# A change to a kernel

A Trainium2 kernel in raw Bass. Each change is traced through the code before it is run; then its result is given, and at the end why.

## The inputs

From the reference program:

~~~python
D_MODEL = 1024
BATCH = 1
SEQ = 128
DEPTH = 1
DEC_BATCH = 1
DEC_SEQ = 1024
PAST_LEN = 128
GRID_W = 64
CONV_WIDTH = D_MODEL // 2
MLSTM_HEADS = 4
MLSTM_DH = (D_MODEL // 2) // MLSTM_HEADS
MLSTM_W = MLSTM_HEADS * MLSTM_DH
MLSTM_CHUNK = 64
N_DIRS = 2
IN_COLS = 3 * CONV_WIDTH + 4 * MLSTM_W + 2 * N_DIRS * MLSTM_HEADS
PEER_HEADS = 8
PEER_DQ = 256
PEER_NKEYS = 128
PEER_N = PEER_NKEYS * PEER_NKEYS
PEER_TOPK = 16
PEER_BLOCK = 128
EPS = 1e-6
kernel_name = 'hymba_shortconv_bimlstm_peer_dit_step'
_drawn_inputs = setup_inputs
def setup_inputs(seed: int = 0) -> dict:
    key = jax.random.key(seed)
    ks = jax.random.split(key, 24)
    nrm = jax.random.normal
    D = D_MODEL
    f = jnp.float32
    return {
        'x_prompt': nrm(ks[0], (BATCH, SEQ, D), f),
        'x_sample': nrm(ks[1], (DEC_BATCH, DEC_SEQ, D), f),
        'state_C': 0.5 * nrm(ks[2], (DEC_BATCH, DEPTH, N_DIRS, MLSTM_HEADS, MLSTM_DH, MLSTM_DH), f),
        'state_n': 0.5 * nrm(ks[3], (DEC_BATCH, DEPTH, N_DIRS, MLSTM_HEADS, MLSTM_DH), f),
        'state_m': nrm(ks[4], (DEC_BATCH, DEPTH, N_DIRS, MLSTM_HEADS), f),
        'c': nrm(ks[5], (DEC_BATCH, D), f),
        'c_ctx': nrm(ks[6], (D,), f),
        'w_ada': 0.5 * D ** -0.5 * nrm(ks[7], (DEPTH, D, 6 * D), f),
        'b_ada': 0.01 * nrm(ks[8], (DEPTH, 6 * D), f),
        'g_norm1': 1.0 + 0.01 * nrm(ks[9], (DEPTH, D), f),
        'w_in': D ** -0.5 * nrm(ks[10], (DEPTH, D, IN_COLS), f),
        'b_igate': 0.1 * nrm(ks[11], (DEPTH, N_DIRS, MLSTM_HEADS), f),
        'b_fgate': 3.0 + 0.1 * nrm(ks[12], (DEPTH, N_DIRS, MLSTM_HEADS), f),
        'conv_w': 3.0 ** -0.5 * nrm(ks[13], (DEPTH, 3, CONV_WIDTH), f),
        'conv_b': 0.01 * nrm(ks[14], (DEPTH, CONV_WIDTH), f),
        'g_mlstm': 1.0 + 0.01 * nrm(ks[15], (DEPTH, MLSTM_HEADS, MLSTM_DH), f),
        'w_out': D ** -0.5 * nrm(ks[16], (DEPTH, D, D), f),
        'g_norm2': 1.0 + 0.01 * nrm(ks[17], (DEPTH, D), f),
        'peer_wq': D ** -0.5 * nrm(ks[18], (DEPTH, D, PEER_HEADS * PEER_DQ), f),
        'peer_k1': (PEER_DQ // 2) ** -0.5 * nrm(ks[19], (DEPTH, PEER_NKEYS, PEER_DQ // 2), f),
        'peer_k2': (PEER_DQ // 2) ** -0.5 * nrm(ks[20], (DEPTH, PEER_NKEYS, PEER_DQ // 2), f),
        'peer_u': D ** -0.5 * nrm(ks[21], (DEPTH, PEER_N, D), f),
        'peer_v': 0.3 * nrm(ks[22], (DEPTH, PEER_N, D), f),
        'g_final': 1.0 + 0.01 * nrm(ks[23], (D,), f),
    }
def setup_inputs(seed=0):
    import zlib
    import numpy as np
    out = dict(_drawn_inputs(seed))
    spreads = {}
    factors = {'state_C': 33.956,
     'state_n': 51.495,
     'state_m': 22.08,
     'g_norm1': 2.841,
     'conv_b': 44.738,
     'g_mlstm': 64.0,
     'g_norm2': 60.64,
     'g_final': 32.042}
    for name, (base, spread) in spreads.items():
        noise = np.random.default_rng([zlib.crc32(name.encode()), seed]).standard_normal(out[name].shape)
        drawn = base * np.exp(spread * noise) if base else spread * noise
        out[name] = __import__('jax').numpy.asarray(drawn.astype(out[name].dtype))
    for name, factor in factors.items():
        out[name] = (out[name] * factor).astype(out[name].dtype)
    return out
~~~

## The kernel

This version passes the check below. Parts that the changes do not touch are left out, as marked.

~~~python
from contextlib import ExitStack
import concourse.bass as bass
from concourse import mybir
ALU = mybir.AluOpType
ACT = mybir.ActivationFunctionType
F32 = mybir.dt.float32
U32 = mybir.dt.uint32
X = mybir.AxisListType.X
P = 128
D = 1024
KC = D // P
NT = 9
TOK = NT * P
BANK = 512
HEADS = 4
# ... lines 16 to 26 left out
def carry_wait(nc, t, engine):
    spot = t["carry"]
    if engine == "act":
        nc.scalar.copy(spot[:, 0:1], t["ident"][:, 0:1])
# ... lines 31 to 34 left out
def modulation_stage(nc, ctx, t, ident, hT, room, gates, g_in, started):
# ... lines 36 to 40 left out
    with ExitStack() as own:
        def sb(name, shape):
            return own.enter_context(nc.sbuf_tensor(name, shape, F32))
        def psum(name, shape):
            return own.enter_context(nc.psum_tensor(name, shape, F32))
        def sem(name):
            return ctx.enter_context(nc.semaphore(name))
# ... lines 48 to 50 left out
        xt, square, st = sb("xt", [P, NT, D]), sb("square", [P, D]), sb("st", [P, NT, 4])
        g1, gain, shift = sb("g1", [P, KC]), sb("gain", [P, KC, 2]), sb("shift", [P, KC, 2])
        diag = sb("rstd_diag", [P, NT, P])
# ... lines 54 to 57 left out
        x_in = t["x_in"] = [sem(f"x_in{i}") for i in range(NT)]
# ... lines 59 to 67 left out
        with nc.Block() as block:
            @block.sync
            def _(sp):
# ... lines 71 to 88 left out
                for i in range(2, NT):
# ... lines 90 to 100 left out
            def _(pool):
# ... lines 102 to 104 left out
                nc.gpsimd.affine_select(out=ident[:], in_=ident[:], compare_op=ALU.is_equal, fill=0.0,
                                        base=0, pattern=[[-1, P]], channel_multiplier=1).then_inc(started, 1)
            @block.scalar
            def _(act):
# ... lines 109 to 113 left out
                def evict_low(i):
                    act.wait_ge(turned, i + 1)
                    c = condition(i)
                    for k in range(HALF):
                        last = nc.scalar.activation(place(i, k), ps[i % FULL][:, k], ACT.Identity,
                                                    bias=shift[:, k, c:c + 1], scale=gain[:, k, c:c + 1])
# ... lines 120 to 123 left out
                for i in range(NT):
                    evict_low(i)
                    if i + 3 < NT:
                        root(i + 3)
            @block.tensor
            def _(pe):
# ... lines 130 to 160 left out
                for i in range(FULL, NT):
                    turn(i)
                    multiply(i + FIRST - FULL)
                for j in range(NT + FIRST - FULL, PIECES):
                    multiply(j)
            @block.vector
            def _(dve):
                def bias(j):
# ... lines 169 to 171 left out
                def scale(i):
                    dve.wait_ge(x_in[i], 16)
                    nc.vector.tensor_tensor_reduce(out=square[:], in0=xt[:, i], in1=xt[:, i], scale=1.0,
# ... lines 175 to 194 left out
                bias(0)
                bias(1)
                scale(0)
                scale(1)
                bias(2)
                bias(3)
                scale(2)
# ... lines 202 to 207 left out
                for j in range(2):
                    ks = slice(4 * j, 4 * j + 4)
                    column = ps_col[:, 2 + j, :].rearrange("p (q r) -> p q r", r=32)[:, :, 0:2]
                    nc.vector.scalar_tensor_tensor(out=gain[:, ks], in0=column, scalar=1.0,
                                                   in1=g1[:, ks].unsqueeze(2).to_broadcast([P, 4, 2]),
# ... lines 213 to 215 left out
                for i in range(NT):
                    evict_high(i)
                    if i + 3 < NT:
                        scale(i + 3)
                    if i:
                        bias(i + 3)
def mod_vector(t, cond, v):
    return t["mod"][cond, v * D:(v + 1) * D].partition_broadcast(P)
def context_stage(nc, ctx, t, ident, hT, gates, s, room):
    W = DH + 1
    HD = HEADS * DH
    NL = NT - 1
# ... lines 228 to 230 left out
    neg_u, decay, cols, masks, select = s["neg_u"], s["decay"], s["cols"], s["masks"], s["select"]
    conv, gm = s["conv"], s["gm"]
    h2 = s["ch2"]
    with ExitStack() as own:
        def sb(name, shape, dt=F32):
            return own.enter_context(nc.sbuf_tensor(name, shape, dt))
        def psum(name, shape):
            return own.enter_context(nc.psum_tensor(name, shape, F32))
        def sem(name):
            return ctx.enter_context(nc.semaphore(name))
# ... lines 241 to 249 left out
        chunks = lambda a: a.rearrange("h (c n) -> h c n", c=NT)
        cp = room[:, 11 * TOK:11 * TOK + KINDS * HD].rearrange("p (i h n) -> p i h n", i=KINDS, h=HEADS)
        ktok, sT, hsum = (sb(n, [P, HEADS, P])[:] for n in ("ctx_ktok", "ctx_sT", "ctx_hsum"))
        vtok = sb("ctx_vtok", [P, HEADS, W])[:]
        seen = vT[:].rearrange("p (d h n) -> p d h n", d=2, h=HEADS)
        kw = kT[:].rearrange("p (d h n) -> p d h n", d=2, h=HEADS)
# ... lines 256 to 258 left out
        ends, newm = sb("ends", [HEADS, 3, NT]), sb("newm", [HEADS, 2])
# ... lines 260 to 273 left out
        ps_cols = four[:, 3]
# ... lines 275 to 284 left out
        g_exp, g_turned, cols_ready, gp_taken = sem("g_exp"), sem("g_turned"), sem("cols_ready"), sem("gp_taken")
        consts, small_in, wo_in, vec_in = sem("c_consts"), sem("c_small_in"), sem("c_wo_in"), sem("c_vec_in")
        sides_done, sides_taken = sem("c_sides_done"), sem("c_sides_taken")
        spread, argued, exped = sem("c_spread"), sem("c_argued"), sem("c_exped")
        weighted, ready = sem("c_weighted"), sem("c_ready")
# ... lines 290 to 300 left out
        with nc.Block() as block:
# ... lines 302 to 337 left out
            def _(pool):
                nc.gpsimd.memset(select[:], 1.0)
                nc.gpsimd.memset(vtok[:, :, DH:W], 1.0)
                nc.gpsimd.memset(masks[:], 1.0)
                nc.gpsimd.iota(iota[:], pattern=[[1, TOPK]], base=0, channel_multiplier=0,
                               allow_small_or_imprecise_dtypes=True)
                pool.drain()
                nc.gpsimd.affine_select(out=masks[:, 0], in_=masks[:, 0], compare_op=ALU.is_ge, fill=0.0,
                                        base=0, pattern=[[1, P]], channel_multiplier=-1)
                nc.gpsimd.affine_select(out=masks[:, 1], in_=masks[:, 1], compare_op=ALU.is_ge, fill=0.0,
                                        base=0, pattern=[[-1, P]], channel_multiplier=1)
                nc.gpsimd.affine_select(out=select[:], in_=select[:], compare_op=ALU.is_equal, fill=0.0,
                                        base=0, pattern=[[-1, HEADS], [0, P]], channel_multiplier=1)
# ... lines 351 to 353 left out
            def _(pe):
# ... lines 355 to 387 left out
                def outer(d):
                    pe.wait_ge(weighted, d + 1)
                    if d:
                        pe.wait_ge(kv_taken, d)
                    for h in range(HEADS):
                        last = nc.tensor.matmul(wide(2)[:, h // 2, h % 2], kw[:, d, h], vtok[:, h], start=True,
                                                stop=True)
                    last.then_inc(kv_done, 1)
                def numerators(d):
                    pe.wait_ge(ready, d + 1)
                    pe.wait_ge(num_taken, d + 1)
                    for h in range(HEADS):
                        last = nc.tensor.matmul(wide(0)[:, h // 2, h % 2], seen[:, d, h], vtok[:, h], start=True,
# ... lines 401 to 405 left out
                for d in range(2):
                    for kind, src in enumerate((gmb, em)):
                        for c in range(NT):
                            at = ((d * 2 + kind) * NT + c) * HEADS
                            last = nc.tensor.transpose(ps_cols[:, at:at + HEADS], src[d][:, c * P:(c + 1) * P],
# ... lines 411 to 419 left out
                pe.wait_ge(cols_ready, 1)
# ... lines 421 to 473 left out
            def _(act):
                def gate_exps(d):
                    act.wait_ge(g_args, d + 1)
                    nc.scalar.activation(decay[:, d], decay[:, d], ACT.Exp)
                    nc.scalar.activation(em[d], em[d], ACT.Exp).then_inc(g_exp, 1)
                def take_head(n):
# ... lines 480 to 482 left out
                    nc.scalar.copy(cp[:, 0:3, h, :], src[:, 0:3])
                    nc.scalar.activation(cp[:, Q, h, :], src[:, Q], ACT.Copy, scale=float(DH) ** -0.5)
                    nc.scalar.copy(cp[:, K:OG + 1, h, :], src[:, K:OG + 1]).then_inc(head_taken, 1)
                act.wait_ge(g_forget, 1)
                for func, scale, bias in ((ACT.Abs, 1.0, 0.0), (ACT.Exp, -1.0, 0.0), (ACT.Ln, 1.0, 1.0)):
                    for d in range(2):
                        nc.scalar.activation(lg[d], gf[d] if func == ACT.Abs else lg[d], func, scale=scale, bias=bias)
                    act.drain()
                nc.scalar.copy(t["carry"][:, 0:1], ident[:, 0:1]).then_inc(g_log, 1)
                take_head(0)
                take_head(1)
                gate_exps(0)
                gate_exps(1)
                take_head(2)
                take_head(3)
                for b, out in ((0, ktok), (1, vtok[:, :, 0:DH]), (2, sT)):
                    act.wait_ge(sides_done, b + 1)
                    nc.scalar.copy(out, heads(b)).then_inc(sides_taken, 1)
# ... lines 501 to 508 stand in the diff
                act.drain()
                nc.scalar.activation(cp[:, OG], cp[:, OG], ACT.Sigmoid)
                for d in range(2):
                    act.wait_ge(kv_done, d + 1)
                    nc.scalar.copy(pairs(new[:, d]), wide(2)).then_inc(kv_taken, 1)
                act.wait_ge(h_meansq, 1)
                nc.scalar.activation(den[:, 1, :], den[:, 0, :], ACT.Sqrt).then_inc(h_rooted, 1)
                act.wait_ge(meansq, 1)
                nc.scalar.activation(st[:, 2:3], st[:, 1:2], ACT.Sqrt).then_inc(rooted, 1)
                act.wait_ge(turned, 1)
                nc.scalar.copy(h2T[:], four[:, 2:4].rearrange("p b (k n) -> p (b k) n", n=P)).then_inc(h2T_ready, 1)
                def take_query(h):
                    act.wait_ge(q_done, h + 1)
                    if h >= 2:
                        act.wait_ge(s_done, h - 1)
                    nc.scalar.copy(qs[:, h % 2], four[:, h % 2, 0:2 * P].rearrange("p (s n) -> p s n", s=2))\
                        .then_inc(q_copied, 1)
                def take_scores(h):
# ... lines 527 to 529 left out
                    nc.scalar.copy(sc[:], four[:, 2 + h % 2, 0:2 * P].rearrange("p (s n) -> p s n", s=2))\
                        .then_inc(s_copied, 1)
                def soften(h):
                    act.wait_ge(chosen, h + 1)
                    nc.scalar.activation(ex[:, h], best[:], ACT.Exp, bias=neg_best[:],
                                         accum_out=z[:, h:h + 1]).then_inc(softened, 1)
                take_query(0)
                for h in range(PH):
# ... lines 538 to 540 left out
                    if h == 4:
                        act.wait_ge(first_done, 2)
                        nc.scalar.copy(vT[:], pp[1][:]).then_inc(first_taken, 1)
                    if h == 6:
                        act.wait_ge(first_done, 3)
                        nc.scalar.copy(kT[:], pp[0][:]).then_inc(first_taken, 1)
# ... lines 547 to 550 left out
            def _(dve):
# ... lines 552 to 567 left out
                for d in range(2):
                    nc.vector.scalar_tensor_tensor(out=gf[d], in0=gf[d], scalar=0.0, in1=lg[d], op0=ALU.min,
                                                   op1=ALU.subtract)
                dve.drain()
                for d in range(2):
                    run = (lambda a: a) if d == 0 else (lambda a: a[:, ::-1])
                    end = P - 1 if d == 0 else 0
# ... lines 575 to 577 left out
                    nc.vector.tensor_tensor(gmb[d], gi[d], bsum, ALU.subtract)
# ... lines 579 to 583 left out
                    nc.vector.tensor_copy(ends[:, 0], chunks(top)[:, :, end])
                    nc.vector.tensor_copy(ends[:, 1], chunks(bsum)[:, :, end])
                    first = 1 if d == 0 else NT - 1
# ... lines 587 to 590 left out
                    src = slice(1, NT - 1) if d == 0 else slice(NT - 1, 1, -1)
                    dst = slice(2, NT) if d == 0 else slice(NT - 2, 0, -1)
# ... lines 593 to 595 left out
                    before = ends[:, 2, :].unsqueeze(2).to_broadcast([HEADS, NT, P])
# ... lines 597 to 599 left out
                    nc.vector.tensor_tensor(chunks(decay[:, d]), before, chunks(top), ALU.subtract)
                    dve.drain()
                    nc.vector.tensor_tensor(em[d], neg_u[:, d], bsum, ALU.subtract).then_inc(g_args, 1)
# ... lines 603 to 606 left out
                wide_tap = lambda j, n: tap(j).to_broadcast([P, HEADS, n])
                u, y = cp[:, XG], cp[:, CG]
                nc.vector.tensor_tensor(u, cp[:, CG], cp[:, XG], ALU.mult)
                dve.drain()
                nc.vector.tensor_tensor(y, u, wide_tap(1, P), ALU.mult)
                dve.drain()
                nc.vector.tensor_tensor(y, y, wide_tap(3, P), ALU.add)
                for j, to, frm in ((0, slice(1, None), slice(0, -1)), (2, slice(0, -1), slice(1, None))):
                    nc.vector.tensor_tensor(tmp[:, :, 0:P - 1], u[:, :, frm], wide_tap(j, P - 1), ALU.mult)
                    dve.drain()
                    nc.vector.tensor_tensor(y[:, :, to], y[:, :, to], tmp[:, :, 0:P - 1], ALU.add)
                    dve.drain()
                nc.vector.tensor_tensor(cat[:, 0:HEADS], cp[:, BG], y, ALU.mult)
                dve.wait_ge(consts, 1)
                dve.wait_ge(cols_ready, 1)
                for d in range(2):
# ... lines 623 to 629 stand in the diff
                dve.wait_ge(sides_taken, 3)
                for d in range(2):
                    end = P - 1 if d == 0 else 0
                    dve.wait_ge(exped, d + 1)
                    nc.vector.tensor_tensor(kw[:, d], ktok, seen[:, d, :, end:end + 1].to_broadcast([P, HEADS, P]),
                                            ALU.mult).then_inc(weighted, 1)
                    dve.drain()
                    nc.vector.tensor_tensor(seen[:, d], seen[:, d],
                                            masks[:, d, :].unsqueeze(1).to_broadcast([P, HEADS, P]), ALU.mult)
                    dve.drain()
                    nc.vector.tensor_tensor(seen[:, d], seen[:, d], sT, ALU.mult).then_inc(ready, 1)
                for d in range(2):
                    dve.wait_ge(num_done, d + 1)
                    two = lambda a: a.rearrange("p (b h) -> p b h", b=2)
                    tail = wide(0)[:, :, :, DH]
# ... lines 645 to 649 left out
                    nc.vector.tensor_tensor(den[:, 0, :], den[:, 0, :], cols[:, d, 1, 0, :], ALU.max)
# ... lines 651 to 653 left out
                    r = two(den[:, 1, :]).unsqueeze(3).to_broadcast([P, 2, 2, P])
# ... lines 655 to 668 left out
                nc.vector.tensor_tensor(hsum, hsum, den[:, 0, :].unsqueeze(2).to_broadcast([P, HEADS, P]), ALU.mult)\
                    .then_inc(h_ready, 1)
                dve.wait_ge(h_turned, 1)
                nc.vector.tensor_tensor(tmp[:], heads(2), gm[:].unsqueeze(2).to_broadcast([P, HEADS, P]), ALU.mult)
# ... lines 673 to 683 left out
                nc.vector.tensor_tensor_reduce(out=h2[:], in0=x1, in1=x1, scale=1.0, scalar=0.0,
# ... lines 685 to 694 left out
                for h in range(PH):
# ... lines 696 to 712 left out
                    nc.vector.tensor_tensor(cand.rearrange("p (a b) -> p a b", a=TOPK),
                                            val[:, 0, :].unsqueeze(2).to_broadcast([P, TOPK, TOPK]),
                                            val[:, 1, :].unsqueeze(1).to_broadcast([P, TOPK, TOPK]), ALU.add)
# ... lines 716 to 733 left out
                    nc.vector.tensor_tensor(onehot, iota[:].unsqueeze(1).to_broadcast([P, 2 * TOPK, TOPK]),
                                            flat.unsqueeze(2).to_broadcast([P, 2 * TOPK, TOPK]), ALU.is_equal)
                    dve.drain()
                    by_side = onehot.rearrange("p (s k) j -> p s k j", s=2)
                    nc.vector.tensor_tensor(by_side, by_side,
                                            ind[:].unsqueeze(2).to_broadcast([P, 2, TOPK, TOPK]), ALU.mult)
# ... lines 740 to 750 left out
BODY = ["ktok", "og", "vtok", "s", "u0", "a0", "cg", "kv0", "xg", "num0", "u1", "a1", "k", "kv1", "bg",
        "num1", "q", "v", "hT"]
NJ = len(BODY)
PROJ = {"cg": CG, "xg": XG, "bg": BG, "q": Q, "k": K, "v": V, "og": OG}
def region_of(name):
    return BODY.index(name) % 2
def left_out(h, name, region=None):
    if h < HEADS - 1:
        return 0
    return sum(BODY.index(x) < BODY.index(name) and region in (None, region_of(x)) for x in HANDED_ON)
def job_done(h, name):
    return h * NJ + (BODY.index(name) + 1 - left_out(h, name))
def region_free(h, name):
    r, j = region_of(name), BODY.index(name)
    before = sum(region_of(x) == r for x in BODY[:j])
    return r, h * sum(region_of(x) == r for x in BODY) + (1 + before - left_out(h, name, r))
def evicted(h, name):
    r, value = region_free(h, name)
    return r, value + 1
# ... lines 770 to 776 stand in the diff
            return own.enter_context(nc.sbuf_tensor(name, shape, F32))
        def sem(name):
            return ctx.enter_context(nc.semaphore(name))
        w, qT, kT, vT = s["w"], s["qT"], s["kT"], s["vT"]
        neg_u, decay, cols, masks, select = s["neg_u"], s["decay"], s["cols"], s["masks"], s["select"]
        conv, gm, ring = s["conv"], s["gm"], cx["ring"]
        by_tile = lambda a: a.rearrange("p (c n) -> p c n", c=NL)
# ... lines 784 to 789 stand in the diff
        y = sb("y", [P, NL * P])
        dec = sb("dec", [P, NL])
        den = sb("den", [P, 2, NL])
        mixed = sb("mixed_rows", [P, 2, NL * P])
        dot, gelu, wt, rz = sb("c_dot", [P, PH * TOPK]), sb("c_gelu", [P, PH * TOPK]), cx["wt"], sb("c_rz", [P, PH])
        acc = cx["acc"]
        region = [own.enter_context(nc.psum_tensor(f"region{r}", [P, 3 * BANK], F32)) for r in range(2)]
        w_in = s["w_in"]
        RS = cx["slots"]
        PICKS = PH * TOPK
        V_PICKS = sum(map(sum, BESIDE)) - PICKS
# ... lines 801 to 807 stand in the diff
        combined = sem("combined")
        mixed_out = [sem("conv_out"), sem("mlstm_out")]
        def wait_evicted(eng, h, name):
            r, value = evicted(h, name)
            eng.wait_ge(free[r], value)
        def reg(name):
            return region[region_of(name)]
        def toks(name):
            return reg(name)[:, 0:NL * P]
        def tiles(name):
            return reg(name)[:, 0:NL * P].rearrange("p (c n) -> p c n", c=NL)
        def wide(name):
            return reg(name)[:].rearrange("p (b n) -> p b n", b=3)[:, :, 0:3 * W].rearrange(
                "p b (c n) -> p b c n", c=3)
        def wide_at(name, c):
            return reg(name)[:, (c // 3) * BANK + (c % 3) * W:(c // 3) * BANK + (c % 3 + 1) * W]
        with nc.Block() as block:
            @block.sync
            def _(sp):
                def load_w(h, name):
                    sp.dma_start(w[:, PROJ[name]], t["w_in"][h, PROJ[name]]).then_inc(w_in[PROJ[name]], 16)
                def store_mixed(h, g, name):
                    wait_evicted(sp, h, name)
                    sp.dma_start(t["cat"][:, :, g * HEADS + h, :].rearrange("n p c -> p n c"),
                                 mixed[:, g].rearrange("p (n c) -> p n c", n=NL)).then_inc(mixed_out[g], 16)
# ... lines 833 to 835 left out
                for h in range(HEADS):
                    for name in BODY:
                        to = h + (2 if name in HANDED_ON else 1)
                        if name in PROJ and to < HEADS and not (name in HANDED_ON and h == HEADS - 1):
                            sp.wait_ge(jobs_done, job_done(h, name))
# ... lines 841 to 843 left out
                        if name == "num0":
                            sp.wait_ge(jobs_done, job_done(h, "num0"))
                            sp.dma_start(states[:, NL - 1], t["state"][1, h]).then_inc(state_in[1], 16)
                        elif name == "num1" and h < HEADS - 1:
                            sp.wait_ge(jobs_done, job_done(h, "num1"))
                            sp.dma_start(states[:, 0], t["state"][0, h + 1]).then_inc(state_in[0], 16)
                        elif name == "bg" and h == HEADS - 1:
                            sp.wait_ge(jobs_done, job_done(h, "bg"))
                            for a in range(2):
                                sp.dma_start(wo[:, :, a * BANK:(a + 1) * BANK],
                                             t["w_out"][:, :, a * BANK:(a + 1) * BANK]).then_inc(wo_in[a], 16)
                            sp.dma_start(gfin, t["g_final"].partition_broadcast(P)).then_inc(wo_in[1], 16)
                for d in range(2):
                    sp.wait_ge(mixed_out[d], 16 + 16 * HEADS)
            @block.gpsimd
            def _(pool):
                for r in range(2):
                    nc.gpsimd.memset(t["junk"][:, r:r + 1], 1.0).then_inc(free[r], 1)
                nc.gpsimd.memset(vtok[:, :, DH:W], 1.0)
# ... lines 863 to 869 stand in the diff
                    nc.gpsimd.indirect_dma_start(
                        out=ring[:, k % RS, :], out_offset=None, in_=t["uv_rows"],
                        in_offset=bass.IndirectOffsetOnAxis(ap=s["cexpert"][:, side, pick:pick + 1], axis=0),
                    ).then_inc(c_rows_in[k % RS], 16)
            @block.tensor
            def _(pe):
                def project(name, head, free_at):
                    pe.wait_ge(w_in[PROJ[name]], 16 * (HEADS + head))
                    pe.wait_ge(free[free_at[0]], free_at[1])
                    for k in range(KC):
                        for a, b in ((0, BANK), (BANK, NL * P)):
                            last = nc.tensor.matmul(reg(name)[:, a:b], w[:, PROJ[name], k, :], hT[:, k, P + a:P + b],
                                                    start=(k == 0), stop=(k == KC - 1))
                    last.then_inc(jobs_done, 1)
                def body(h):
                    def take(name):
                        r, value = region_free(h, name)
                        pe.wait_ge(free[r], value)
# ... lines 888 to 892 left out
                    def turn(name, src):
                        for c in range(NL):
                            last = nc.tensor.transpose(tiles(name)[:, c], src[:, c * P:(c + 1) * P], ident[:])
                        last.then_inc(jobs_done, 1)
                    take("ktok")
                    turn("ktok", kT)
# ... lines 899 to 902 left out
                    for c in range(NL):
                        last = nc.tensor.matmul(tiles("s")[:, c], kT[:, c * P:(c + 1) * P], qT[:, c * P:(c + 1) * P],
                                                start=True, stop=True)
                    last.then_inc(jobs_done, 1)
                    def spread_rows(d):
                        for src, name in ((neg_u, f"u{d}"), (decay, f"a{d}")):
# ... lines 909 to 912 left out
                            last.then_inc(jobs_done, 1)
                    def outer(d):
                        pe.wait_ge(weighted, h * 2 + (d + 1))
                        take(f"kv{d}")
                        for c in range(NL):
                            last = nc.tensor.matmul(wide_at(f"kv{d}", c), kw[:, c, :], vtok[:, c, :],
                                                    start=True, stop=True)
                        last.then_inc(jobs_done, 1)
                    def numerators(d):
                        pe.wait_ge(ready, h * 2 + (d + 1))
# ... lines 923 to 925 left out
                        for c in range(NL):
                            last = nc.tensor.matmul(wide_at(f"num{d}", c), seen[:, c, :], vtok[:, c, :],
# ... lines 928 to 930 left out
                        last.then_inc(jobs_done, 1)
                    spread_rows(0)
                    project_own("cg")
                    outer(0)
                    project_own("xg")
                    numerators(0)
                    spread_rows(1)
                    project_next("k")
                    outer(1)
                    project_own("bg")
                    numerators(1)
                    project_next("q")
                    project_next("v")
                    pe.wait_ge(h_ready, h + 1)
                    take("hT")
                    for c in range(NL):
                        last = nc.tensor.transpose(tiles("hT")[:, c], hsum[:, c, :], ident[:])
                    last.then_inc(jobs_done, 1)
                    if h < HEADS - 1:
                        for name in HANDED_ON:
                            wait_evicted(pe, h, name)
                for h in range(HEADS):
                    body(h)
            @block.scalar
            def _(act):
                EVICT = {"q": (qT, float(DH) ** -0.5), "k": (kT, 1.0), "v": (vT, 1.0)}
                def body(h):
                    def evict(name, out, src, func=ACT.Copy, scale=1.0):
                        act.wait_ge(jobs_done, job_done(h, name))
                        nc.scalar.activation(out, src, func, scale=scale).then_inc(free[region_of(name)], 1)
                    def evict_next(name):
# ... lines 962 to 974 stand in the diff
                        out = num if d else hsum
                        for c in range(NL):
                            last = nc.scalar.activation(out[:, c, :], wide_at(f"num{d}", c)[:, 0:DH], ACT.Copy,
                                                        scale=den[:, 1, c:c + 1])
                        last.then_inc(free[region_of(f"num{d}")], 1)
                    def squares():
                        act.wait_ge(combined, h + 1)
                        for c in range(NL):
# ... lines 983 to 990 stand in the diff
                    exps(1)
                    evict_next("k")
                    divide(1)
                    squares()
                    act.wait_ge(meansq, h + 1)
                    nc.scalar.activation(den[:, 1, :], den[:, 0, :], ACT.Sqrt).then_inc(rooted, 1)
                    evict_next("q")
                    evict_next("v")
                def context_gelu():
                    act.wait_ge(c_read, PICKS)
                    nc.scalar.activation(gelu[:], dot[:], ACT.Gelu).then_inc(c_gelued, 1)
                for h in range(HEADS):
                    body(h)
            @block.vector
            def _(dve):
# ... lines 1006 to 1008 left out
                def context(until):
                    for k in range(done[0], until):
                        if k == PICKS:
# ... lines 1012 to 1014 left out
                            dve.drain()
                            by_head = wt.rearrange("p (h k) -> p h k", h=PH)
                            nc.vector.tensor_tensor(by_head, by_head,
                                                    rz[:].unsqueeze(2).to_broadcast([P, PH, TOPK]), ALU.mult)
                            dve.drain()
                        dve.wait_ge(c_rows_in[k % RS], 16 * (k // RS + 1))
                        row = ring[:, k % RS, :]
                        if k < PICKS:
                            nc.vector.tensor_tensor_reduce(out=row, in0=row, in1=s["ch2"][:], scale=1.0, scalar=0.0,
                                                           op0=ALU.mult, op1=ALU.add,
                                                           accum_out=dot[:, k:k + 1]).then_inc(c_read, 1)
                        else:
                            nc.vector.scalar_tensor_tensor(out=acc[:], in0=row, scalar=wt[:, k - PICKS:k - PICKS + 1],
                                                           in1=acc[:], op0=ALU.mult, op1=ALU.add).then_inc(c_read, 1)
                            dve.drain()
                    done[0] = max(done[0], until)
# ... lines 1031 to 1056 stand in the diff
                        order = list(range(NL - 1)) if d == 0 else list(range(NL - 1, 0, -1))
                        for c in order:
                            last = nc.vector.scalar_tensor_tensor(out=states[:, c + 1 if d == 0 else c - 1],
                                                           in0=states[:, c], scalar=dec[:, c:c + 1],
                                                           in1=wide_at(f"kv{d}", c), op0=ALU.mult, op1=ALU.add)
                            if c == order[-1]:
                                last.then_inc(free[region_of(f"kv{d}")], 1)
                            dve.drain()
                    def combine(d):
                        dve.wait_ge(jobs_done, job_done(h, f"num{d}"))
                        tail = wide(f"num{d}")[:, :, :, DH]
                        nc.vector.tensor_copy(den[:, 1, 0:6].rearrange("p (b c) -> p b c", b=2), tail[:, 0:2])
                        nc.vector.tensor_copy(den[:, 1, 6:NL], tail[:, 2, 0:2])
                        dve.drain()
                        nc.vector.scalar_tensor_tensor(out=den[:, 0, :], in0=den[:, 1, :], scalar=-1.0,
                                                       in1=den[:, 1, :], op0=ALU.mult, op1=ALU.max)
                        dve.drain()
                        nc.vector.tensor_tensor(den[:, 0, :], den[:, 0, :], cols[:, d, 1, 1:, h], ALU.max)
                        dve.drain()
# ... lines 1076 to 1082 stand in the diff
                    beside(h, 2)
                    dve.wait_ge(jobs_done, job_done(h, "xg"))
# ... lines 1085 to 1091 stand in the diff
                    for tap, (to, frm) in ((0, (slice(1, None), slice(0, -1))), (2, (slice(0, -1), slice(1, None)))):
                        yr = y[:].rearrange("p (r n) -> p r n", n=GRID)
                        ur = u.rearrange("p (r n) -> p r n", n=GRID)
                        nc.vector.scalar_tensor_tensor(out=yr[:, :, to], in0=ur[:, :, frm],
                                                       scalar=conv[:, h, tap:tap + 1], in1=yr[:, :, to],
                                                       op0=ALU.mult, op1=ALU.add)
                        dve.drain()
                    beside(h, 3)
                    chain(1)
                    beside(h, 4)
                    dve.wait_ge(jobs_done, job_done(h, "bg"))
                    dve.wait_ge(mixed_out[0], h * 16 + 16)
                    nc.vector.tensor_tensor(mixed[:, 0], toks("bg"), y[:], ALU.mult)\
                        .then_inc(free[region_of("bg")], 1)
                    combine(1)
                    wait_evicted(dve, h, "num0")
                    wait_evicted(dve, h, "num1")
                    nc.vector.tensor_tensor(hsum, hsum, num[:], ALU.add).then_inc(combined, 1)
                    dve.wait_ge(squared, h + 1)
# ... lines 1111 to 1115 left out
                    nc.vector.tensor_tensor(hsum, hsum, den[:, 0, :].unsqueeze(2).to_broadcast([P, NL, P]),
                                            ALU.mult).then_inc(h_ready, 1)
                    beside(h, 5)
                    dve.wait_ge(jobs_done, job_done(h, "hT"))
                    dve.wait_ge(mixed_out[1], h * 16 + 16)
                    nc.vector.scalar_tensor_tensor(out=mixed[:, 1], in0=toks("hT"), scalar=gm[:, h:h + 1],
                                                   in1=og, op0=ALU.mult, op1=ALU.mult)\
                        .then_inc(free[region_of("hT")], 1)
                for h in range(HEADS):
                    body(h)
def peer_stage(nc, ctx, t, ident, room, cx, wo, gfin, wo_in):
    NL = NT - 1
# ... lines 1128 to 1138 left out
    with ExitStack() as own:
        def sb(name, shape, dt=F32):
            return own.enter_context(nc.sbuf_tensor(name, shape, dt))
        def psum(name, shape):
            return own.enter_context(nc.psum_tensor(name, shape, F32))
        def sem(name):
            return ctx.enter_context(nc.semaphore(name))
# ... lines 1146 to 1192 left out
        with nc.Block() as block:
# ... lines 1194 to 1219 left out
            def _(pool):
                nc.gpsimd.iota(iota[:], pattern=[[1, TOPK]], base=0, channel_multiplier=0,
# ... lines 1222 to 1248 left out
            def _(pe):
# ... lines 1250 to 1292 left out
                with pe.Fori(0, NL) as i:
                    for h in range(PH):
# ... lines 1295 to 1297 left out
                        for k in range(UNIT):
# ... lines 1299 to 1309 left out
                            if h in MIX_UNITS and k == (MIX_AFTER + 1) * GROUP - 1:
                                mix_quarter(i + 1, MIX_UNITS.index(h))
# ... lines 1312 to 1314 left out
            def _(act):
                def query(i, h):
# ... lines 1317 to 1319 left out
                    nc.scalar.copy(qs[:], ps_q[:]).then_inc(q_copied, 1)
                def scores(i, h):
                    act.wait_ge(s_done, i * PH + (h + 1))
                    nc.scalar.copy(sc[:], ps_s[:]).then_inc(s_copied, 1)
                def soften(i, h):
                    act.wait_ge(chosen, i * PH + (h + 1))
                    nc.scalar.activation(ex[:, h % 2], best[:], ACT.Exp, bias=low[:],
# ... lines 1327 to 1330 left out
                def evict_h2T(n):
                    act.wait_ge(turned, n + 1)
                    nc.scalar.copy(h2T[:], ps_t[:].rearrange("p (k n) -> p k n", k=KC)).then_inc(h2T_ready, 1)
# ... lines 1334 to 1340 left out
                with act.Fori(0, NL) as i:
                    for h in range(PH):
                        for g in range(GROUPS):
# ... lines 1344 to 1347 left out
                            for k in range(g * GROUP, (g + 1) * GROUP):
                                act.wait_ge(summed, i * U_T + (h * UNIT + k + 1 + RING - DIAG))
                                nc.scalar.activation(diag[:, k % DIAG, :], ident[:], ACT.Copy,
                                                     scale=wt[:, h % 2, k:k + 1]).then_inc(diagonal, 1)
# ... lines 1352 to 1364 left out
            def _(dve):
# ... lines 1366 to 1381 left out
                def choose_sums(i, h):
                    dve.drain()
                    nc.vector.tensor_tensor(cand.rearrange("p (a b) -> p a b", a=TOPK),
                                            val[:, 0, :].unsqueeze(2).to_broadcast([P, TOPK, TOPK]),
                                            val[:, 1, :].unsqueeze(1).to_broadcast([P, TOPK, TOPK]), ALU.add)
# ... lines 1387 to 1399 left out
                def choose_experts(i, h):
# ... lines 1401 to 1405 left out
                    nc.vector.tensor_tensor(onehot, iota[:].unsqueeze(1).to_broadcast([P, 2 * TOPK, TOPK]),
                                            flat.unsqueeze(2).to_broadcast([P, 2 * TOPK, TOPK]), ALU.is_equal)
                    dve.drain()
                    by_side = onehot.rearrange("p (s k) j -> p s k j", s=2)
                    nc.vector.tensor_tensor(by_side, by_side,
                                            ind[:].unsqueeze(2).to_broadcast([P, 2, TOPK, TOPK]), ALU.mult)
# ... lines 1412 to 1426 left out
                def residual(n, gate1):
# ... lines 1428 to 1433 left out
                    nc.vector.tensor_tensor_reduce(out=next_h[:], in0=next_x[:], in1=next_x[:], scale=1.0, scalar=0.0,
# ... lines 1435 to 1453 left out
                def context_end():
# ... lines 1455 to 1459 left out
                    nc.vector.tensor_tensor_reduce(out=c_gate2, in0=c_x1, in1=c_x1, scale=1.0, scalar=0.0,
# ... lines 1461 to 1485 left out
                with dve.Fori(0, NL) as i:
                    nc.vector.tensor_copy(h2[:], next_h[:])
                    dve.drain()
                    for h in range(PH):
                        for g in range(GROUPS):
                            for k in range(g * GROUP, (g + 1) * GROUP):
                                dve.wait_ge(rows_in[k % RING], i * (16 * PH * UNIT // RING)
                                            + 16 * (h * (UNIT // RING) + k // RING + 1))
                                last = nc.vector.tensor_tensor_reduce(
                                    out=uv[:, k % RING, 0:D], in0=uv[:, k % RING, 0:D], in1=h2[:], scale=1.0,
# ... lines 1496 to 1498 left out
                            if g in CHOOSE_AFTER:
                                CHOICE[CHOOSE_AFTER.index(g)](i, h + 1)
# ... lines 1501 to 1512 left out
                    nc.vector.tensor_tensor_reduce(out=h2[:], in0=x1[:], in1=x1[:], scale=1.0, scalar=0.0,
# ... lines 1514 to 1522 left out
def build(nc, t):
    with ExitStack() as ctx:
        def sb(name, shape):
            return ctx.enter_context(nc.sbuf_tensor(name, shape, F32))
# ... lines 1527 to 1535 left out
        NL = NT - 1
        t["g_in"] = ctx.enter_context(nc.semaphore("g_in"))
        with ExitStack() as early:
# ... lines 1539 to 1547 left out
            with ExitStack() as both:
# ... lines 1549 to 1552 left out
                for name, shape in (("w", [P, KINDS, KC, P]), ("qT", [P, NL * P]), ("kT", [P, NL * P]),
                                    ("vT", [P, NL * P]), ("neg_u", [HEADS, 2, TOK]), ("decay", [HEADS, 2, TOK]),
                                    ("cols", [P, 2, 2, NT, HEADS]), ("masks", [P, 2, P]), ("select", [HEADS, HEADS, P]),
# ... lines 1556 to 1563 left out
def layouts(i):
# ... lines 1565 to 1571 left out
    out = {
        "x": np.concatenate([a["x_prompt"].reshape(1, P, D), a["x_sample"].reshape(NT - 1, P, D)]),
# ... lines 1574 to 1590 left out
OUTS = {"y": (NT, P, D), "new_C": (2, HEADS, DH, DH), "new_n": (2, HEADS, DH, 1), "new_m": (HEADS, 2)}
SCRATCH = {"mod": (2, 6 * D), "cat": (NT - 1, P, 2 * HEADS, P), "x1c": (P, D)}
def kernel(**inputs):
# ... lines 1594 to 1604 left out
    return (y[0].reshape(1, P, D), y[1:].reshape(1, (NT - 1) * P, D),
            r["out_new_C"].reshape(1, 1, 2, HEADS, DH, DH), r["out_new_n"].reshape(1, 1, 2, HEADS, DH),
            r["out_new_m"].T.reshape(1, 1, 2, HEADS))
~~~

## The check

Each version is built for the chip and then run in the instruction-level simulator with its race detector on. The run must end, and the outputs must be finite and agree with the reference within bounds. A version can fail by a data race, a semaphore race, a deadlock, NaN or inf, wrong values, a read of memory that it has not written, or a refusal by the build. The simulator fills memory that was never written with NaN and refuses most reads of bytes that still belong to an earlier tile.

## Change 1, to the kernel above

~~~diff
--- before.py
+++ after.py
@@ -501,8 +501,10 @@
                 act.wait_ge(first_done, 1)
                 nc.scalar.activation(qT[:], pp[0][:], ACT.Copy, scale=float(DH) ** -0.5).then_inc(first_taken, 1)
                 act.wait_ge(g_turned, 1)
-                nc.scalar.copy(cols[:].rearrange("p a b c h -> p (a b c h)"), ps_cols[:, 0:16 * NT])\
-                    .then_inc(cols_ready, 1)
+                by_kind = ps_cols[:, 0:16 * NT].rearrange("p (a b n) -> p a b n", a=2, b=2)
+                flat_cols = cols[:].rearrange("p a b c h -> p a b (c h)")
+                nc.scalar.activation(flat_cols[:, :, 0], by_kind[:, :, 0], ACT.Copy, scale=-1.0)
+                nc.scalar.copy(flat_cols[:, :, 1], by_kind[:, :, 1]).then_inc(cols_ready, 1)
                 for d in range(2):
                     act.wait_ge(argued, d + 1)
                     nc.scalar.activation(seen[:, d], seen[:, d], ACT.Exp).then_inc(exped, 1)
@@ -623,7 +625,7 @@
                     dve.wait_ge(spread, d + 1)
                     for h in range(HEADS):
                         last = nc.vector.tensor_scalar(seen[:, d, h], heads(d)[:, h], cols[:, d, 0, 0, h:h + 1], 0.0,
-                                                       ALU.add, ALU.min)
+                                                       ALU.subtract, ALU.min)
                     last.then_inc(argued, 1)
                 dve.drain()
                 nc.vector.memset(t["tock"][:, 0:1], 0.0).then_inc(num_taken, 1)
@@ -770,7 +772,8 @@
 def mixer_stage(nc, ctx, t, ident, hT, s, cx, wo, gfin, wo_in):
     W = DH + 1
     NL = NT - 1
-    BESIDE = ((17, 10, 7, 6, 9, 15), (17, 10, 7, 6, 9, 15), (16, 9, 7, 6, 9, 14), (17, 10, 7))
+    BESIDE = ((17, 11, 8, 7, 10, 13), (17, 11, 8, 7, 10, 9), (17, 11, 8, 7, 10, 13), (17, 11, 8))
+    MASK_AFTER = 12
     GELU_HEAD = 2
     with ExitStack() as own:
         def sb(name, shape):
@@ -784,6 +787,7 @@
         og, u = cx["spare"][0], cx["spare"][1]
         ktok, sT, qa, kw, hsum = (by_tile(a) for a in cx["spare"][2:7])
         vtok = sb("vtok", [P, NL, W])
+        sT_back = sb("sT_back", [P, NL, P])
         seen = sb("seen", [P, NL, P])
         states = sb("states", [P, NL, W])
         num = sb("num", [P, NL, P])
@@ -801,7 +805,7 @@
         cx["v_done"] = V_PICKS
         c_rows_in, c_read, c_gelued = cx["rows_in"], cx["read"], sem("c_gelued")
         jobs_done, free = sem("jobs_done"), [sem("region_free0"), sem("region_free1")]
-        exped, den_ready, squared = sem("exped"), sem("den_ready"), sem("h_squared")
+        masked, den_ready, squared = sem("masked"), sem("den_ready"), sem("h_squared")
         weighted, ready = sem("k_weighted"), sem("seen_ready")
         h_ready, rooted = sem("h_ready"), sem("h_rooted")
         meansq, state_in = sem("h_meansq"), [sem("state_in0"), sem("state_in1")]
@@ -863,7 +867,15 @@
                 pool.drain()
                 for d in range(2):
                     nc.gpsimd.memset(t["junk"][:, 2 + d:3 + d], 1.0).then_inc(mixed_out[d], 16)
+                starts = [sum(map(sum, BESIDE[:h])) for h in range(HEADS)]
                 for k in range(PICKS + V_PICKS):
+                    if k - MASK_AFTER in starts:
+                        wait_evicted(pool, starts.index(k - MASK_AFTER), "s")
+                        nc.gpsimd.affine_select(out=sT_back[:], in_=sT, compare_op=ALU.is_ge, fill=0.0, base=0,
+                                                pattern=[[0, NL], [-1, P]], channel_multiplier=1)
+                        pool.drain()
+                        nc.gpsimd.affine_select(out=sT, in_=sT, compare_op=ALU.is_ge, fill=0.0, base=0,
+                                                pattern=[[0, NL], [1, P]], channel_multiplier=-1).then_inc(masked, 1)
                     if k >= RS:
                         pool.wait_ge(c_read, k - RS + 1)
                     side, pick = divmod(k, PICKS)
@@ -962,13 +974,26 @@
                         if h < HEADS - 1:
                             out, scale = EVICT[name]
                             evict(name, out[:], toks(name), scale=scale)
+                    if h == GELU_HEAD:
+                        context_gelu()
                     evict("ktok", ktok, tiles("ktok"))
                     evict("og", og, toks("og"), func=ACT.Sigmoid)
                     evict("vtok", vtok[:, :, 0:DH], tiles("vtok"))
                     evict("s", sT, tiles("s"))
                     def exps(d):
-                        wait_evicted(act, h, f"u{d}")
-                        nc.scalar.activation(seen[:], seen[:], ACT.Exp).then_inc(exped, 1)
+                        act.wait_ge(jobs_done, job_done(h, f"u{d}"))
+                        for c in range(NL):
+                            last = nc.scalar.activation(seen[:, c, :], tiles(f"u{d}")[:, c], ACT.Relu, scale=-1.0,
+                                                        bias=cols[:, d, 0, c + 1, h:h + 1])
+                        last.then_inc(free[region_of(f"u{d}")], 1)
+                        act.drain()
+                        nc.scalar.activation(seen[:], seen[:], ACT.Exp, scale=-1.0)
+                        act.drain()
+                        end = P - 1 if d == 0 else 0
+                        for c in range(NL):
+                            last = nc.scalar.activation(kw[:, c, :], ktok[:, c, :], ACT.Copy,
+                                                        scale=seen[:, c, end:end + 1])
+                        last.then_inc(weighted, 1)
                         evict(f"a{d}", qa, tiles(f"a{d}"))
                     def divide(d):
                         act.wait_ge(den_ready, h * 2 + (d + 1))
@@ -983,8 +1008,6 @@
                             last = nc.scalar.activation(kw[:, c, :], hsum[:, c, :], ACT.Square,
                                                         accum_out=den[:, 1, c:c + 1])
                         last.then_inc(squared, 1)
-                    if h == GELU_HEAD:
-                        context_gelu()
                     exps(0)
                     evict("cg", u, toks("cg"))
                     divide(0)
@@ -1031,26 +1054,16 @@
                 def beside(h, place):
                     context(sum(map(sum, BESIDE[:h])) + sum(BESIDE[h][:place + 1]))
                 def body(h):
-                    def arguments(d):
-                        dve.wait_ge(jobs_done, job_done(h, f"u{d}"))
-                        for c in range(NL):
-                            last = nc.vector.tensor_scalar(seen[:, c, :], tiles(f"u{d}")[:, c],
-                                                           cols[:, d, 0, c + 1, h:h + 1], 0.0, ALU.add, ALU.min)
-                        last.then_inc(free[region_of(f"u{d}")], 1)
                     def weights(d):
                         end = P - 1 if d == 0 else 0
-                        dve.wait_ge(exped, h * 2 + (d + 1))
-                        wait_evicted(dve, h, "ktok")
+                        if d == 0:
+                            dve.wait_ge(masked, h + 1)
+                        dve.wait_ge(weighted, h * 2 + (d + 1))
                         wait_evicted(dve, h, f"a{d}")
                         nc.vector.tensor_copy(dec[:], qa[:, :, end])
-                        nc.vector.tensor_tensor(kw, ktok, seen[:, :, end:end + 1].to_broadcast([P, NL, P]),
-                                                ALU.mult).then_inc(weighted, 1)
                         dve.drain()
                         nc.vector.tensor_tensor(qa, qa, by_tile(qT[:]), ALU.mult)
-                        nc.vector.tensor_tensor(seen[:], seen[:],
-                                                masks[:, d, :].unsqueeze(1).to_broadcast([P, NL, P]), ALU.mult)
-                        dve.drain()
-                        nc.vector.tensor_tensor(seen[:], seen[:], sT, ALU.mult).then_inc(ready, 1)
+                        nc.vector.tensor_tensor(seen[:], seen[:], sT_back[:] if d else sT, ALU.mult).then_inc(ready, 1)
                     def chain(d):
                         dve.wait_ge(state_in[d], h * 16 + 16)
                         dve.wait_ge(jobs_done, job_done(h, f"kv{d}"))
@@ -1076,7 +1089,6 @@
                         nc.vector.reciprocal(den[:, 1, :], den[:, 0, :]).then_inc(den_ready, 1)
                         dve.drain()
                     beside(h, 0)
-                    arguments(0)
                     weights(0)
                     beside(h, 1)
                     chain(0)
@@ -1085,7 +1097,6 @@
                     nc.vector.tensor_tensor(u, toks("xg"), u, ALU.mult)\
                         .then_inc(free[region_of("xg")], 1)
                     combine(0)
-                    arguments(1)
                     weights(1)
                     nc.vector.tensor_scalar(y[:], u, conv[:, h, 1:2], conv[:, h, 3:4], ALU.mult, ALU.add)
                     dve.drain()
~~~

### Trace

1. The hunks in order.
- Context ACT: `cols` is written in two halves, kind 0 negated and kind 1 plain, and `cols_ready` sits on the second.
- Context DVE: `ALU.add` becomes `ALU.subtract`.
- Constants: `BESIDE` is enlarged and `MASK_AFTER = 12` is added.
- New SBUF buffer `sT_back` [P, 8, 128], 4096 B per partition.
- Semaphore `exped` becomes `masked`.
- Pool: two `affine_select` per head, writing `sT_back` and `sT`.
- ACT: gelu moves to the head of the body; `exps` now evicts u{d}, exponentiates and writes `kw`.
- DVE: `arguments` is gone; `weights` waits on `masked` and `weighted`, and drops the `kw` product, the mask product and one drain.

2. Layout of `cols`. The transposes write at `((d * 2 + kind) * NT + c) * HEADS`, so 144 columns are a=d, b=kind, n=(c h) of 36. `by_kind[:, :, 0]` and `flat_cols[:, :, 0]` are both [P, 2, 36]. Do both halves land before a reader? The ScalarE queue is strict FIFO and `cols_ready` is on the later copy, the same form as `last.then_inc` elsewhere. Kind 0 = -gmb.

3. Signs. In context, x - (-gmb), then min 0, gives the old argument. In the mixer, `Relu` with scale -1 and bias -gmb gives max(-(x+gmb), 0) = -min(x+gmb, 0), and `Exp` with scale -1 restores exp(min(..)). The argument is never positive, so no overflow. Printed readers of `cols` outside this use kind 1 only (`cols[:, d, 1, 0, :]`, `cols[:, d, 1, 1:, h]`), which is unchanged.

4. Operands. Bias `cols[:, d, 0, c + 1, h:h + 1]` and scale `seen[:, c, end:end + 1]` are [P, 1] fp32 in SBUF. Reading PSUM from ScalarE is allowed. The selects touch SBUF only, as GpSimd must. The pattern `[[0, NL], [1, P]]` has a zero step like the existing `[[-1, HEADS], [0, P]]`.

5. Mask direction. `tiles("s")[:, c]` is kT.T @ qT, so partition = key and column = query. Old `masks[:, 0]` keeps n - p >= 0; the new `sT` select uses step 1, multiplier -1, the same. `sT_back` uses step -1, multiplier 1, equal to `masks[:, 1]`. `sT_back` reads unmasked `sT` first, and `pool.drain()` stands before the in-place select, so neither the overwrite nor stale cores interfere.

6. Counts. Heads sum to 17+11+8+7+10+13=66, then 62, 66 and 36, total 230. `V_PICKS` = 102 against 95 before. `starts` = [0, 66, 128, 194], so masks fall at k = 12, 78, 140, 206, all below 230. Four `masked` increments meet `h + 1` = 1..4. Heads 0 and 1 total 128 = `PICKS`.

7. Can Pool and DVE deadlock? At k=12 Pool waits for s of head 0: free[1] goes 1 (memset), 2 (og), 3 (s), and evicted gives 3. PE and ACT reach that without DVE. DVE `beside(0, 0)` needs k up to 16, past the mask, and Pool releases it. Head 1: Pool stops at 78; DVE needs only k<=65 in head 0, so head 0 finishes and hT is evicted before `beside(1, 0)`; PE then takes ktok(1). Head 2: stop at 140, while gelu needs picks up to 127, all issued. Head 3: 206, with head 2 needing up to 193. In each case c_read conditions for earlier k are met by DVE picks that precede the stop.

8. Gelu at the head of body(2): ACT waits `c_read` 128, reached in `beside(1, 5)`, which follows `h_ready` and needs nothing from ACT body 2. DVE then meets k == 128 in `beside(2, 0)` after evicting hT(1). The printed waits form no cycle; lines 1012-1014 are left out.

9. Second half of a head. ACT `exps(1)` needs job u1; PE takes region 0 after xg, which DVE frees before `combine(0)`. a1 takes region 1 after num0, which ACT frees in `divide(0)`, ahead of `exps(1)`. `outer(1)` waits for `weighted`, raised by ACT before a1 is evicted. DVE `weights(1)` waits for both. It advances.

10. Overwriting `seen`. ACT writes it in `exps(1)` after `divide(0)`; `den_ready` follows DVE's wait on job num0, whose matmuls read `seen`. PE matmuls complete in order. For head h+1 the same holds through num1 and `divide(1)`. Inside `exps`, drains separate Relu, Exp and the copies. DVE multiplies `seen` in place only after `weighted`, on the last copy that reads it.

11. Overwriting `kw`. Readers are outer(0) and outer(1), jobs before num0 and num1, so the chains above cover `exps(1)` and `squares()`. Between `squares()` and the next `exps(0)` stands ACT's wait on `meansq`, which DVE raises after `squared`. `ktok` is written by ACT's eviction and read after two drains; its next overwrite follows `weighted`, outer(1) and num1. The removed DVE wait on ktok guarded only the removed product.

12. `sT` and `sT_back` across heads. DVE reads `sT_back` in `weights(1)`, then drains and runs `combine(1)`, raising `den_ready`; ACT `divide(1)` waits on it, and only later evicts s(h+1), which Pool waits for. So Pool's next write of `sT_back` follows the read. ACT's next write of `sT` follows Pool's selects through `masked` and DVE.

13. The dropped drain in `weights`. `dec` is copied from `qa`, then a drain, then `qa` is multiplied. The `seen` product does not touch `qa`. Does `ready` on it cover the `qa` write? The VectorE page of the Trainium skill has the next op start only after the pipe empties, unless it is not held, and warns that this does not make data visible to a same-engine reader; the reader here is PE, through the semaphore of the later op on a strict FIFO. The loop behind `argued` relies on the same shape (four writes, one later event). The earlier drain protected only `seen` against its own second product, which is gone.

14. PSUM. u{d} is in region 0, while PE writes a{d} in region 1; each is 3 whole banks. free[0] gets u's increment from ACT instead of DVE, and PE's `take` still serialises the producers, so each wait has a single set of increments.

15. Unprinted matter: the SBUF total cannot be formed, and `sT_back` adds 4 KiB. The peer stage's use of `v_done` is also unseen; 95 before was odd, so no rounding is evident there.

16. Forecast: no fault appears in the printed lines. The riskiest access is Pool's write of `sT_back` and `sT`, closed by `wait_evicted(pool, ..., "s")` and `dve.wait_ge(masked, h + 1)`. Remaining doubt is SBUF room and the hidden tail. It should pass.

Verdict before the run: it passes the check (chance of passing: 82 in 100).

### Result

The version failed with a data race.

~~~text
RaceCondition: Single-core race (core 0)
READ(vtok) without proper synchronization with prior op WRITE(vtok) which is Pool instruction #20, but this READ is only synchronized with Pool instructions through #19.
Prior Instruction I-2329 :  PL Memset out=[dt.float32@vtok_set+128:[[1032, 128], [129, 8]]] mode=Const constant=1065353216 
Current Instruction I-3336 :  PE Matmult wait:S[region_free1]>=4 out=[dt.float32@region1_set:[[1536, 128], [1, 129]]] in=[dt.float32@vtok_set:[[1032, 128], [1, 129]], dt.float32@room_set+11264:[[16384, 128], [1, 128]]] start_tensor_calc=True stop_tensor_calc=True tile_size=(128, 128) tile_position=(0, 0) 
~~~

## Trying a fix

The READ is a mixer matmul of `outer(0)`: `kv0` takes region 1 at 1 + 3 = 4, matching `region_free1` >= 4. It reads `vtok` with its ones column, which Pool #20, the memset of `vtok[:, :, DH:W]`, writes. Pool raises `free` before that memset, so `take` synchronizes PE only through #19. Formerly DVE raised `weighted` after `beside(h, 0)`, whose `c_rows_in` waits cover gathers issued after the memset and its drain. Change 1 lets ACT raise `weighted` after copies in `exps`; ACT waits for neither those gathers nor `masked`, so the ordering vanished. A repair must place the memset before a signal that PE already waits for. Initializing the column before both `free` increments covers every later reader and keeps ACT's early start; waiting for `masked` in `outer` would add an unneeded dependency.

~~~diff
--- before.py
+++ after.py
@@ -862,7 +862,8 @@
             @block.gpsimd
             def _(pool):
+                nc.gpsimd.memset(vtok[:, :, DH:W], 1.0)
+                pool.drain()
                 for r in range(2):
                     nc.gpsimd.memset(t["junk"][:, r:r + 1], 1.0).then_inc(free[r], 1)
-                nc.gpsimd.memset(vtok[:, :, DH:W], 1.0)
                 pool.drain()
                 for d in range(2):
~~~

The ones column is now complete before either `free` semaphore leaves zero, and PE waits on `free` before every projection or transpose, so `outer(0)` follows the memset. No semaphore count and no SBUF size changes, and the memset waits for nothing, so no deadlock is added. The run stopped in head 0, so a later race in `seen`, `kw` or `sT_back`, or trouble in the unseen tail, may still show; the recounted chains for those buffers hold. Chance of passing: 84 in 100.

The patched version passed the check.

The pass confirms that `outer` now finds the ones column ordered before it; the patched version was not run on a chip. The patch cures the fault and keeps the whole change. It gives up the overlap of the `vtok` memset with PE's work behind the first `free` counts. The forecast's "before every projection or transpose" rests for `turn` of `vtok` on left-out lines, but `outer` prints its own `take`. The try's "must" is too strict: a wait added in PE, on any count that Pool raises after the memset, would also order the two.

## Why change 1 failed

The rule is that engines are ordered only through semaphores, so a count vouches for the instruction it sits on and for what that instruction's engine had waited for or drained before it, and for nothing that the producer's engine does later. The Trainium skill's big-picture page has engines as independent processors that synchronize only so. Before the change, the gather waits in DVE's `context` protected the column, though they were there for the `ring` rows. A chip has the same hole, since an unset column would corrupt the normaliser column of the state. That it would lose the race in practice is not run and unlikely, as the memset is early.

The trace in hindsight. No step visited the ones column of `vtok`. Step 9 quotes that `outer(1)` waits for `weighted`, "raised by ACT before a1 is evicted", but tests only that the engines advance. Steps 10 and 11 follow `seen`, `kw` and `ktok`, and stop there. It was assumed that moving the increment of `weighted` from DVE to ACT keeps everything PE had learned through it.

The printed code showed otherwise: `outer` reads `vtok[:, c, :]` at width W, while ACT's eviction writes only `0:DH`, so the last column has another writer to look up.

Step 16 is false where it says that no fault appears in the printed lines: the memset, the `free` increments before it and the read in `outer` are all printed. It named the Pool writes of `sT_back` and `sT` as the riskiest access. Those are closed, but the older Pool write was the exposed one. The recounts of picks (66, 62, 66, 36, total 230), mask positions and region values hold.

To carry over. When a semaphore's increment moves to another engine, list every operand its waiter reads, including constant columns set once at the start, and check that the new producer, or another wait of the reader, still stands behind each writer. The old producer's unrelated waits may have carried that order.
